# A change to a kernel

A Trainium2 kernel in raw Bass. Each change is traced through the code before it is run; then its result is given, and at the end why.

## The inputs

From the reference program:

~~~python
D_MODEL = 2048
BATCH = 1
SEQ = 256
DEPTH = 1
DEC_BATCH = 8
DEC_SEQ = 4
PAST_LEN = 2048
PAGE_SIZE = 128
N_HEADS = 16
HEAD_DIM = 64
ATTN_WIDTH = N_HEADS * HEAD_DIM
POOL_WIDTH = D_MODEL - ATTN_WIDTH
IN_WIDTH = 3 * ATTN_WIDTH + POOL_WIDTH
POOL_WINDOWS = (2, 4, 8, 16)
N_POOL_GROUPS = len(POOL_WINDOWS)
POOL_GROUP_WIDTH = POOL_WIDTH // N_POOL_GROUPS
POOL_BUF = max(POOL_WINDOWS) - 1
DILATED = ((128, 1), (512, 4), (2048, 16))
MAX_WINDOW = max(w for w, _ in DILATED)
QBLOCK = 128
NUM_BUCKETS = 32
MAX_DISTANCE = MAX_WINDOW
N_GROUPS = 4
EXPERTS_PER_GROUP = 4
N_EXPERTS = N_GROUPS * EXPERTS_PER_GROUP
TOP_K_INNER = 2
D_EXPERT = 512
EPS = 1e-6
SCALE = HEAD_DIM ** -0.5
NEG_INF = -1e30
kernel_name = 'hymba_pool_dilated_hmoe_step'
_drawn_inputs = setup_inputs
def setup_inputs(seed: int = 0) -> dict:
    key = jax.random.key(seed)
    ks = jax.random.split(key, 24)
    win_buf = min(MAX_WINDOW, PAST_LEN)
    nrm = jax.random.normal
    def w(k, shape, fan_in):
        return nrm(k, shape, jnp.float32) * fan_in ** -0.5
    return {
        'x_prompt': nrm(ks[0], (BATCH, SEQ, D_MODEL), jnp.float32),
        'x_sample': nrm(ks[1], (DEC_BATCH, DEC_SEQ, D_MODEL), jnp.float32),
        'cache_k': nrm(ks[2], (DEPTH, DEC_BATCH, win_buf, N_HEADS, HEAD_DIM), jnp.float32),
        'cache_v': nrm(ks[3], (DEPTH, DEC_BATCH, win_buf, N_HEADS, HEAD_DIM), jnp.float32),
        'state_pool': nrm(ks[4], (DEPTH, DEC_BATCH, POOL_BUF, POOL_WIDTH), jnp.float32),
        'rel_bias': 0.5 * nrm(ks[5], (NUM_BUCKETS, N_HEADS), jnp.float32),
        'ln1_w': 1.0 + 0.1 * nrm(ks[6], (DEPTH, D_MODEL), jnp.float32),
        'w_in': w(ks[7], (DEPTH, D_MODEL, IN_WIDTH), D_MODEL),
        'q_norm_w': 1.0 + 0.1 * nrm(ks[8], (DEPTH, HEAD_DIM), jnp.float32),
        'k_norm_w': 1.0 + 0.1 * nrm(ks[9], (DEPTH, HEAD_DIM), jnp.float32),
        'w_pool': w(ks[10], (DEPTH, N_POOL_GROUPS, POOL_GROUP_WIDTH, POOL_GROUP_WIDTH), POOL_GROUP_WIDTH),
        'pool_scale': 1.0 + 0.1 * nrm(ks[11], (DEPTH, POOL_WIDTH), jnp.float32),
        'w_o': w(ks[12], (DEPTH, D_MODEL, D_MODEL), D_MODEL),
        'ln2_w': 1.0 + 0.1 * nrm(ks[13], (DEPTH, D_MODEL), jnp.float32),
        'w_router_group': w(ks[14], (DEPTH, D_MODEL, N_GROUPS), D_MODEL),
        'b_router_group': 0.01 * nrm(ks[15], (DEPTH, N_GROUPS), jnp.float32),
        'w_router_expert': w(ks[16], (DEPTH, D_MODEL, N_EXPERTS), D_MODEL),
        'b_router_expert': 0.01 * nrm(ks[17], (DEPTH, N_EXPERTS), jnp.float32),
        'w_gate': w(ks[18], (DEPTH, N_EXPERTS, D_MODEL, D_EXPERT), D_MODEL),
        'w_up': w(ks[19], (DEPTH, N_EXPERTS, D_MODEL, D_EXPERT), D_MODEL),
        'w_down': w(ks[20], (DEPTH, N_EXPERTS, D_EXPERT, D_MODEL), D_EXPERT),
    }
def setup_inputs(seed=0):
    import zlib
    import numpy as np
    out = dict(_drawn_inputs(seed))
    spreads = {}
    factors = {'q_norm_w': 2.925, 'b_router_group': 64.0, 'b_router_expert': 9.675}
    for name, (base, spread) in spreads.items():
        noise = np.random.default_rng([zlib.crc32(name.encode()), seed]).standard_normal(out[name].shape)
        drawn = base * np.exp(spread * noise) if base else spread * noise
        out[name] = __import__('jax').numpy.asarray(drawn.astype(out[name].dtype))
    for name, factor in factors.items():
        out[name] = (out[name] * factor).astype(out[name].dtype)
    return out
~~~

## The kernel

This version passes the check below. Parts that the changes do not touch are left out, as marked.

~~~python
from contextlib import ExitStack
import math
import numpy as np
import concourse.bass as bass
from concourse import mybir
from concourse.alu_op_type import AluOpType as ALU
F32 = mybir.dt.float32
I32 = mybir.dt.int32
BF16 = mybir.dt.bfloat16
ACT = mybir.ActivationFunctionType
AX = mybir.AxisListType
P = 128
D = 2048
DC = D // P
SEQ, DEC_B, DEC_T, PAST = 256, 8, 4, 2048
NS = DEC_B * DEC_T
# ... lines 17 to 21 left out
PW = D - AW
IN_W = 3 * AW + PW
TILE = 512
POOL_W = (2, 4, 8, 16)
BUF = 15
# ... lines 27 to 34 left out
SLOTS = 6
SLOT = 4096
# ... lines 37 to 57 left out
def shape_constants():
# ... lines 59 to 81 left out
    for g, w in enumerate(POOL_W):
# ... lines 83 to 85 left out
        for b in range(DEC_B):
            for t in range(DEC_T):
                at = BUF + t
                for r in range(at - w + 1, at + 1):
                    if r < BUF:
                        pool[b * BUF + r, 1536 + g * 32 + b * 4 + t] = 1.0 / w
                    else:
                        pool[b * 4 + r - BUF, 1664 + g * 32 + b * 4 + t] = 1.0 / w
                pool[b * 4 + t, 1664 + g * 32 + b * 4 + t] -= 1.0
    out["c_pool"] = pool
    eye = np.eye(P, dtype=np.float32)
# ... lines 97 to 99 left out
    out["c_eye"] = np.concatenate([eye, eye[::-1], own], axis=1).copy()
# ... lines 101 to 113 left out
        self.eng, self.sem, self.n = eng, sem, 0
# ... lines 115 to 130 left out
def build(nc, a, o, ctx):
    def sb(name, shape, dt=F32):
        return ctx.enter_context(nc.sbuf_tensor(name, shape, dt))
    def sem(name):
        return ctx.enter_context(nc.semaphore(name))
    ring = sb("ring", [P, SLOTS, SLOT])
    HT = sb("HT", [P, DC * TOK])
    X = sb("X", [P, 3 * D])
    Z = sb("Z", [P, 3 * IN_W])
    eye2 = sb("eye2", [P, 2 * P + 8])
    small = sb("small", [P, 16 + 16 + 128 + 8 + 16 * 20 + 20 + 16])
# ... lines 142 to 147 left out
    PS = ctx.enter_context(nc.psum_tensor("PS", [P, 8, TILE], F32))
# ... lines 149 to 151 left out
    x_rows = X[:, :].rearrange("p (c d) -> p c d", d=D)
    z = Z[:, :].rearrange("p (c n) -> p c n", n=IN_W)
    eye, flip = eye2[:, 0:P], eye2[:, P:2 * P]
    own4, own32 = eye2[:, 2 * P:2 * P + 4], eye2[:, 2 * P + 4:2 * P + 8]
    ln1T, ln2T = small[:, 0:16], small[:, 16:32]
    qkw = small[:, 32:160].rearrange("p (w d) -> p w d", d=HD)
    pscale = small[:, 160:168]
    wr = small[:, 168:488].rearrange("p (c n) -> p c n", n=20)
    rb = small[:, 488:508]
    relP = small[0:33, 508:524]
# ... lines 162 to 164 left out
    k_tile = [v.rearrange("p (s n) -> p s n", n=AW) for v in (ring[:, 4, 0:3 * AW], ring[:, 5, 0:3 * AW], X[:, 3072:6144])]
    q_tile = [ring[:, 4 + n, 3 * AW:4 * AW] for n in range(2)]
# ... lines 167 to 174 left out
    state = X[0:DEC_B * BUF, 4096:5120]
# ... lines 176 to 180 left out
    part, fold = zT[:, 0:TILE], aux[:, 3776:3776 + NS]
    dT = [zT[:, :].rearrange("p (b t) -> p b t", b=2), ring[:, 3, 3 * AW:3 * AW + 2 * TOK].rearrange("p (c t) -> p c t", t=TOK)]
    v_tile = [ring[:, 2 * n:2 * n + 2, :].rearrange("p a n -> p (a n)")[:, 0:7 * AW].rearrange(
        "p (s n) -> p s n", n=AW) for n in range(2)]
    T = ring[:, 4, :].rearrange("p (h n) -> p h n", h=H)
    c_one = ring[0:33, 5, 0:384]
    c_pool = ring[:, 5, 0:1792]
    wpool = ring[:, 5, 1792:3840].rearrange("p (g c e) -> p g c e", g=4, c=2)
    x1T = X[:, 0:DC * TOK].rearrange("p (c t) -> p c t", t=TOK)
    route = X[:, 4608:4608 + 653]
    R = X[:, 5264:5264 + 460]
    LG = X[0:20, 5728:5728 + TOK]
    R2 = X[:, 6016:6144]
    Pm = Z[:, 2048:3200].rearrange("p (c k n) -> p c k n", c=3, k=3)
    GT = gates[:, 0:(NQ + 2) * GV].rearrange("p (n v) -> p n v", v=GV)
    GS = [gates[:, (NQ + 2 + n) * GV:(NQ + 3 + n) * GV] for n in range(2)]
    XG = [X[:, n * D:(n + 1) * D] for n in range(2)]
    HTG = [v.rearrange("p (c t) -> p c t", t=4 * CAP) for v in (HT[:, 0:4096], Z[:, 4096:8192])]
    OUT = [Z[:, 8192 + 2048 * n:10240 + 2048 * n] for n in range(2)]
    SGT = [Z[:, 256 * n:256 * n + 256].rearrange("p (h t) -> p h t", t=P) for n in range(2)]
    SIL, HID = Z[:, 512:1024], Z[:, 1024:1536]
    HIDT = Z[:, 1536:2048].rearrange("p (f t) -> p f t", t=P)
    SR, SG = Z[:, 3200:3456], Z[:, 3456:3712]
    selb = [ranks[:, 2 * P + 12 + 16 * c:2 * P + 28 + 16 * c] for c in range(PASSES)]
    slot_no = route[:, 2 * P + 1:2 * P + 1 + CAP]
    g_scr = nc.dram_tensor("g_scr", (H, 384), F32).ap()
    q_scr = nc.dram_tensor("q_scr", (NS, AW), F32).ap()
    near_scr = nc.dram_tensor("near_scr", (P, 512), F32).ap()
    xT_scr = nc.dram_tensor("xT_scr", (P, DC * TOK), F32).ap()
# ... lines 210 to 215 stand in the diff
    x1_stored, x1_last = sem("x1_stored"), sem("x1_last")
    xT_kept, xT_stored, xT_in = sem("xT_kept"), sem("xT_stored"), [sem(f"xT_in{g}") for g in range(4)]
    stored, pstored = sem("stored"), sem("pstored")
    dve_step, act_step = sem("dve_step"), sem("act_step")
    squares, root_in, roots = sem("squares"), sem("root_in"), sem("roots")
    h_turned, h_moved = sem("h_turned"), sem("h_moved")
    rms_ready = sem("rms_ready")
    bias_mm, g_ready = sem("bias_mm"), sem("g_ready")
    proj_done, z_moved, part_moved, fold_ready, fold_done = (
        sem(n) for n in ("proj_done", "z_moved", "part_moved", "fold_ready", "fold_done"))
    normed = sem("normed")
    k_in, q_in = [sem(f"k_in{n}") for n in range(3)], [sem(f"q_in{n}") for n in range(2)]
    q_stored, near_in, k_used, q_zero = sem("q_stored"), sem("near_in"), sem("k_used"), sem("q_zero")
    sTq, sTk, sTq_moved, sTk_moved = (sem(n) for n in ("sTq", "sTk", "sTq_moved", "sTk_moved"))
    near_zero, near_out, near_back = sem("near_zero"), [sem(f"near_out{n}") for n in range(2)], sem("near_back")
    kt_turned, ktn, near_done, near_moved, new_done, new_moved = (
        sem(n) for n in ("kt_turned", "ktn", "near_done", "near_moved", "new_done", "new_moved"))
    scored, sm_in, sm_exp, sm_norm, sm_turned, ptn_moved, ptm_moved = (
        sem(n) for n in ("scored", "sm_in", "sm_exp", "sm_norm", "sm_turned", "ptn_moved", "ptm_moved"))
    v_in = [sem(f"v_in{n}") for n in range(2)]
    vn_in, o_zero, o_done, os_moved, sOT, ot_moved = (
        sem(n) for n in ("vn_in", "o_zero", "o_done", "os_moved", "sOT", "ot_moved"))
    d_done, d_moved, y_done, y_moved = (sem(n) for n in ("d_done", "d_moved", "y_done", "y_moved"))
    pT, qk_moved, pS, s_added, p_negmax, p_exp, p_inv, p_norm = (
        sem(n) for n in ("pT", "qk_moved", "pS", "s_added", "p_negmax", "p_exp", "p_inv", "p_norm"))
# ... lines 241 to 245 left out
        sem(n) for n in ("exp_in", "oh_ready", "rank_done", "pm_ready", "idx_done", "idx_ready", "gates_ready"))
# ... lines 247 to 250 left out
    piece_in = [sem(f"piece_in{n}") for n in range(3)]
# ... lines 252 to 254 left out
        sem(n) for n in ("sr_ready", "sgt_done", "sgt_moved", "sel_ready", "erank_done", "combined", "out_moved"))
# ... lines 256 to 258 left out
    w_in_t = a["w_in"][0].rearrange("(c p) n -> p c n", p=P)
    w_o_t = a["w_o"][0].rearrange("(c p) n -> p c n", p=P)
    xp_t = a["x_prompt"][0].rearrange("(c p) d -> p c d", p=P)
    xs_t = a["x_sample"].rearrange("b t d -> (b t) d")
    def load_half(q, w_t, col, par, half):
        s = 2 * par + half
        q.dma_start(ring[:, s, :].rearrange("p (c n) -> p c n", n=TILE),
                    w_t[:, half * 8:half * 8 + 8, col:col + TILE]).then_inc(landed[s], 16)
    def load_columns(q, w_t, col, par):
        for half in range(2):
            load_half(q, w_t, col, par, half)
    def mid_rows(q, name, b, dst, done):
        q.dma_start(dst, a[name][0, b, PAST - 512:PAST - NEAR].rearrange("(s p) h d -> p s (h d)", p=P)).then_inc(done, 16)
    def far_rows(q, name, b, dst, done):
        src = a[name][0, b, 0:PAST - 512].rearrange("(s x j) h d -> x s j (h d)", j=16, x=32)
        for t in range(DEC_T):
            q.dma_start(dst[t:P:4, :, :], src[:, :, t, :]).then_inc(done, 16)
    def near_rows(q, name, b, dst, done):
        q.dma_start(dst, a[name][0, b, PAST - NEAR:PAST].rearrange("p h d -> p (h d)")).then_inc(done, 16)
# ... lines 278 to 284 stand in the diff
    BASE_WO = [4] * 4
    BASE_MOE = [n + 2 for n in BASE_WO] + [0] * 5
    slots = [ring[:, n, :] for n in range(SLOTS)] + [aux[:, :], Z[:, 4096:8192], Z[:, 8192:12288]]
    RING = (4, 5, 6, 0, 1, 2, 3)
    LATER_SLOTS = (1, 2, 3, 4, 5, 0, 1, 2, 3, 4, 5, 0)
    def ring_slot(i):
        if i < 9:
            return (RING + (7, 8))[i], 1
        return RING[(i - 9) % 7], 2 + (i - 9) // 7
    LOADS = [sum(ring_slot(i)[0] == n for i in range(12 * NE // 2)) for n in range(SLOTS)]
    BASE_LATER = [BASE_MOE[n] + LOADS[n] - (15 if n in (1, 2, 3) else 16) for n in range(SLOTS)]
    QUARTERS = ((g0_used, 0), (gate_done, 0), (u0_used, 0), (up_done, 1), (d0_used, 1), (down_done, 1))
    def slot_of(it, k, j):
        if isinstance(it, int):
            n, nth = ring_slot(48 * it + 12 * k + j)
            return n, 16 * (BASE_MOE[n] + nth)
        n = LATER_SLOTS[j]
# ... lines 302 to 313 stand in the diff
        sp.dma_start(relB[0:32].rearrange("p (b h) -> p b h", h=H),
                     a["small"][0:32, 572:588].unsqueeze(1).to_broadcast([32, DEC_B, H])).then_inc(keys_in, 16)
        def keys(n):
            (far_rows if n % 2 else mid_rows)(sp, "cache_k", n // 2, k_tile[n % 3], k_in[n % 3])
        def queries(b):
            for t in range(DEC_T):
                sp.dma_start(q_tile[b % 2][t:P:4, :],
                             q_scr[b * DEC_T + t:b * DEC_T + t + 1, :].to_broadcast([32, AW])).then_inc(q_in[b % 2], 16)
        keys(0)
        sp.wait_ge(bias_mm, 1)
        keys(1)
        sp.wait_ge(h_turned, 12)
        sp.wait_ge(squares, 3)
        near_rows(sp, "cache_k", 0, near_k, near_in)
        keys(2)
        sp.wait_ge(q_stored, 16)
        queries(0)
        queries(1)
        for n in range(3, 2 * DEC_B):
# ... lines 333 to 342 left out
        for t in range(DEC_T):
# ... lines 344 to 350 left out
        sp.dma_start(state, a["state_pool"][0].rearrange("b r n -> (b r) n")).then_inc(state_in, 16)
# ... lines 352 to 371 left out
        load_columns(sp, w_o_t, TILE, 1)
# ... lines 373 to 376 left out
        for par in range(2):
            sp.wait_ge(wo_done, 4 * par + 4)
            load_columns(sp, w_o_t, (2 + par) * TILE, par)
        sp.wait_ge(s_added, 2 * PAIRS)
        def experts(it, par8):
            last = isinstance(it, int) and it == 1
            def load(k, j, pieces=0):
# ... lines 384 to 387 left out
                if q < 4:
                    dst = slots[n].rearrange("p (q n) -> p q n", n=RUN * TILE)
                    src = w.rearrange("a (q p c) n -> p (a q) (c n)", p=P, c=RUN)
                else:
                    dst = slots[n].rearrange("p (f n) -> p f n", n=D)
                    src = w.rearrange("a (f p) n -> p (a f) n", p=P)
                half = q % 2
                if last and k == 3 and q >= 4:
                    dst = slots[n].rearrange("p (f n) -> p f n", n=D // 2)
                    r = pieces - 1
                    sp.dma_start(dst[:, 2 * r:2 * r + 2, :], src[:, 2 * r:2 * r + 2, half * D // 2:(half + 1) * D // 2]
                                 ).then_inc(landed[n] if r else piece_in[q - 3], 16)
                elif not pieces:
                    sp.dma_start(dst, src[:, half * 2:half * 2 + 2, :]).then_inc(landed[n], 16)
                else:
                    r = pieces - 1
                    sp.dma_start(dst[:, r:r + 1, :], src[:, half * 2 + r:half * 2 + r + 1, :]
                                 ).then_inc(landed[n] if r else piece_in[q - 3], 16)
# ... lines 406 to 425 left out
                        sp.wait_ge(gathered[0], 16)
                    elif i >= 9:
                        both = 1 if last and k == 3 and j in (6, 8, 10) else 0
                        before = i + both - (9 if i < 16 else 7)
                        done, ahead = QUARTERS[before // 2 % 6]
                        sp.wait_ge(done, before // 12 + 1 + ahead)
                    if last and k == 3 and j >= 6:
                        for e in range(2):
                            load(k, j // 2 * 2 + e, 1 + j % 2)
                    else:
                        load(k, j)
        experts(0, 0)
        experts(1, 1)
        sp.wait_ge(idx_ready, 1)
        most = sp.value_load(pidx[0:1, 52:53], min_val=0, max_val=2 * TOK)
        with sp.If(most > P):
            sp.wait_ge(down_done, 9)
            with sp.Fori(1, 2 * PASSES) as c:
                with sp.Fori(0, 2) as j:
# ... lines 445 to 453 stand in the diff
                               a["small"][:, 16 + 4 * q + r:17 + 4 * q + r].rearrange("(p c) n -> p c n", c=RUN),
                               allow_slow_non_contiguous=True).then_inc(ln2_in, 16)
        for b in range(DEC_B):
            pool.wait_ge(near_moved, b + 1)
            for j in range(4):
                pool.dma_start(bass.AP(near_scr.tensor, (b * H + 2 * j) * 512, [[128, 8], [4096, 2], [1, 128]]),
                               near_s[b % 2][32 * j:32 * j + 8, :].rearrange("p (i n) -> p i n", i=2)
                               ).then_inc(near_out[b % 2], 16)
        pool.wait_ge(normed, 4)
        for n, name in ((1, "k"), (2, "v")):
            if n == 2:
                pool.wait_ge(z_moved, 3 + 18)
            pool.dma_start(o[f"{name}_prompt"][0, 0].rearrange("(c p) h d -> p c (h d)", p=P),
                           z[:, 0:2, n * AW:(n + 1) * AW]).then_inc(stored, 16)
            pool.dma_start(o[f"{name}_sample"][0].rearrange("b t h d -> (b t) (h d)"),
                           z[0:NS, 2, n * AW:(n + 1) * AW]).then_inc(stored, 16)
        pool.wait_ge(z_moved, 3 + 24)
        pool.dma_start(o["pool_prompt"][0, 0], z[P - BUF:P, 1, 3 * AW:IN_W]).then_inc(stored, 16)
        for b in range(DEC_B):
            pool.dma_start(o["pool_sample"][0, b, BUF - DEC_T:BUF, :],
                           z[b * DEC_T:(b + 1) * DEC_T, 2, 3 * AW:IN_W]).then_inc(pstored, 16)
# ... lines 475 to 486 left out
        def scatter_columns(half):
            to = bass.IndirectOffsetOnAxis(ap=pidx[:, 57:58], axis=0)
            return pool.indirect_dma_start(out=o["y"].rearrange("t (h d) -> (t h) d", h=2), out_offset=to,
                                           in_=XG[1][:, half * D // 2:(half + 1) * D // 2], in_offset=None,
                                           element_offset=half * D // 2, bounds_check=2 * TOK - 1, oob_is_err=False)
# ... lines 492 to 520 left out
        pool.wait_ge(pstored, 16 * (1 + DEC_B))
        pool.wait_ge(rows_moved, 14)
        pool.dma_start(x1_scr[0:SEQ, D - P:D].rearrange("(c p) d -> p c d", p=P),
                       z[:, 0:2, D - P:D]).then_inc(x1_last, 16)
        pool.dma_start(x1_scr[SEQ:TOK, D - P:D], z[0:NS, 2, D - P:D]).then_inc(x1_last, 16)
# ... lines 526 to 537 left out
        with pool.If(most > P):
            stage_rows(5, 1, 1, 10, 53)
            pool.wait_ge(half_out, 16)
            pool.wait_ge(scattered[1], 32)
            pool.sem_inc(pool_turn, 1)
            gather(0)
            gather(1)
            pool.wait_ge(rows_ready, PASSES)
            pool.wait_ge(targets_ready, PASSES)
            with pool.Fori(0, 2) as j:
                experts(j + 2, added=True)
            with pool.Fori(1, PASSES) as c:
                with pool.Fori(0, 2) as j:
                    experts(c * 4 + j)
                with pool.Fori(0, 2) as j:
                    experts(c * 4 + (j + 2), added=True)
            for n in range(2):
                pool.wait_ge(gathered[n], 16 * (4 * PASSES + 1))
        pool.wait_ge(half_out, 16)
# ... lines 557 to 565 stand in the diff
            m = CHUNKS[k][1]
# ... lines 567 to 576 stand in the diff
            act.activation(xT[:, 4 * g:4 * g + 4, t0:t0 + m],
                           PS[:, TURN_BANKS[n % 4], 0:4 * m].rearrange("p (c t) -> p c t", c=4),
                           ACT.Copy).then_inc(xT_kept, 1)
        act.wait_ge(root_in, 2)
        act.activation(stat[:, 4:7], stat[:, 4:7], ACT.Sqrt).then_inc(roots, 1)
        act.wait_ge(bias_mm, 1)
        act.activation(gS, PS[0:H, 5, 0:384], ACT.Copy).then_inc(g_ready, 1)
        act.wait_ge(g_ready, 1)
        act.dma_start(g_scr, gS).then_inc(g_stored, 16)
        def chunk_out(n, k, bank, done, count):
            m = CHUNKS[k][1]
            act.wait_ge(done, count)
            act.activation(z[0:m, k, n * TILE:(n + 1) * TILE], PS[0:m, bank, :], ACT.Identity,
                           scale=stat[0:m, 8 + k:9 + k]).then_inc(z_moved, 1)
        def head_roots(w):
            for part in range(2):
                act.wait_ge(root_in, 3 + 2 * w + part)
                v = stat[:, 16:48] if part else stat[0:NS, 48:64]
                act.activation(v, v, ACT.Sqrt).then_inc(roots, 1)
        def near_turned(b):
            for g in range(2):
                act.wait_ge(kt_turned, 2 * b + g + 1)
                act.activation(KT[:, g * TILE:(g + 1) * TILE], PS[:, 6 + g, :], ACT.Copy).then_inc(ktn, 1)
# ... lines 600 to 608 left out
        for g in range(32):
# ... lines 610 to 623 left out
            if g == 0:
                act.wait_ge(xT_kept, 12)
                for n in range(4):
                    act.dma_start(xT_scr[:, 4 * n * TOK:4 * (n + 1) * TOK].rearrange("p (c t) -> p c t", t=TOK),
                                  xT[:, 4 * n:4 * n + 4, :]).then_inc(xT_stored, 16)
            if g == 8:
                head_roots(0)
            if g == 10:
                act.wait_ge(sTq, 1)
                act.wait_ge(q_zero, 1)
                for e in range(2):
                    r = slice(64 * e, 64 * e + 64)
                    act.activation(Qall[r].rearrange("p a (b e t) -> p (a b) e t", e=2, t=4)[:, :, e, :],
                                   PS[r, 6, 0:256].rearrange("p (x t) -> p x t", t=4), ACT.Copy).then_inc(sTq_moved, 1)
            if g >= 11 and g % 2 and g < 27:
                near_turned((g - 11) // 2)
            if g >= 12 and g % 2 == 0 and g < 28:
                near_scores((g - 12) // 2)
            if r == 3 and nb < 6:
                load_columns(act, w_in_t, (nb + 2) * TILE, nb % 2)
# ... lines 644 to 650 stand in the diff
                act.activation(kTn, PS[:, 5, 256:512].rearrange("p (a t) -> p a t", t=NS), ACT.Copy).then_inc(sTk_moved, 1)
            if g == 27:
                act.wait_ge(new_done, 1)
                act.activation(SF[:, 7, :].rearrange("p (b a e) -> p b a e", a=PAIRS, e=2),
                               PS[:, 5, 128:256].rearrange("p (a b e) -> p b a e", b=DEC_B, e=2),
                               ACT.Copy).then_inc(new_moved, 1)
            if g == 29:
                act.wait_ge(tables_in, 2)
                act.wait_ge(sm_in, 4)
                act.activation(Pf, Pf, ACT.Exp).then_inc(sm_exp, 1)
        act.wait_ge(sm_turned, 1)
        act.activation(PTn.rearrange("p b (h t) -> p t b h", t=4),
                       PS[:, 5, :].rearrange("p (t b h) -> p t b h", t=4, h=H), ACT.Copy).then_inc(ptn_moved, 1)
        def heads_turned(i):
            act.wait_ge(pT, i + 1)
            act.activation(qT, PS[:, 6, 0:256], ACT.Copy, scale=SCALE).then_inc(qk_moved, 1)
            act.activation(kT, PS[:, 6, 256:512], ACT.Copy).then_inc(qk_moved, 1)
        def pool_out(k):
            act.wait_ge(y_done, k + 1)
# ... lines 670 to 696 left out
        act.activation(stat[:, 113:114], eye[:, 0:1], ACT.Sqrt).then_inc(tables_in, 1)
        for t in range(5):
            c0, c1 = (t * TILE, min(t * TILE + TILE, D - P)) if t < 4 else (D - P, D)
            for k, (t0, m) in enumerate(CHUNKS):
                act.wait_ge(rows_moved, 3 * t + k + 1 if t < 4 else (13, 13, 14)[k])
                act.activation(z[0:m, k, D + c0:D + c1], z[0:m, k, c0:c1], ACT.Square,
# ... lines 703 to 718 left out
        def experts(it, last=False):
            for k in range(4):
# ... lines 721 to 726 left out
                for q in range(4):
# ... lines 728 to 731 left out
                    act.activation(OUT[k % 2][:, q * TILE:(q + 1) * TILE], PS[:, 3 + q, :], ACT.Copy).then_inc(out_moved, 1)
        act.wait_ge(x1_stored, 16 * 8)
        act.wait_ge(x1_last, 32)
        prepared(0, 1)
        experts(0)
        experts(1, last=True)
        act.wait_ge(idx_ready, 1)
        most = act.value_load(pidx[0:1, 52:53], min_val=0, max_val=2 * TOK)
        with act.If(most > P):
            prepared(0, 5)
            with act.Fori(1, 2 * PASSES) as c:
                with act.Fori(0, 2) as j:
                    experts(c * 2 + j)
    @block.tensor
    def _(pe):
        def mm(out, lhsT, rhs, start, stop):
            return pe.matmul(out, lhsT, rhs, start=start, stop=stop, skip_group_check=True)
        for s in (up_done, d0_used, down_done):
            pe.sem_inc(s, 1)
        pe.wait_ge(eye_in, 16)
        def turn_x(n):
            k, g = ORDER[n // 4], n % 4
# ... lines 754 to 759 stand in the diff
                c = 4 * g + q
# ... lines 761 to 767 stand in the diff
            halves = [ring[:, 2 * (n % 2) + h, :].rearrange("p (c n) -> p c n", n=TILE) for h in range(2)]
            def tokens(k, bank, half):
# ... lines 770 to 781 stand in the diff
                tokens(0, 0, 1).then_inc(proj_done, 1)
# ... lines 783 to 790 stand in the diff
                             cc < 4, cc >= DC - 4)
                ins.then_inc(proj_done, 1)
            elif r == 2:
                if n:
# ... lines 795 to 800 stand in the diff
            else:
                tokens(1, 1, 1).then_inc(proj_done, 1)
        def turn_queries():
            pe.wait_ge(normed, 1)
            for pair in range(PAIRS):
                ins = pe.transpose(PS[:, 6, pair * NS:(pair + 1) * NS], z[0:NS, 2, pair * P:(pair + 1) * P],
                                   eye[0:NS, 0:NS])
            ins.then_inc(sTq, 1)
        def turn_near(b):
            pe.wait_ge(near_in, 16 * (b + 1))
            if b:
                pe.wait_ge(ktn, 2 * b)
            else:
                pe.wait_ge(sTq_moved, 2)
            for pair in range(PAIRS):
                ins = pe.transpose(PS[:, 6 + pair // 4, (pair % 4) * P:(pair % 4 + 1) * P],
                                   near_k[:, pair * P:(pair + 1) * P], eye)
                if pair % 4 == 3:
                    ins.then_inc(kt_turned, 1)
        def near_products(b):
# ... lines 821 to 827 left out
            for half in range(2):
                for j in range(4):
                    pair = 4 * half + j
                    ins = mm(PS[32 * j:32 * j + 8, 5, half * P:(half + 1) * P], Qall[:, pair, b * 8:b * 8 + 8],
                             KT[:, pair * P:(pair + 1) * P], True, True)
            ins.then_inc(near_done, 1)
        def turn_new_keys():
            pe.wait_ge(normed, 3)
            pe.wait_ge(near_moved, DEC_B - 1)
            for pair in range(PAIRS):
                ins = pe.transpose(PS[:, 5, 256 + pair * NS:256 + (pair + 1) * NS],
                                   z[0:NS, 2, AW + pair * P:AW + (pair + 1) * P], eye[0:NS, 0:NS])
# ... lines 840 to 844 left out
                    ins = mm(PS[32 * t:32 * t + 32, 5, 128 + pair * H:128 + (pair + 1) * H], kTn[:, pair, :],
                             Qall[:, pair, :].rearrange("p (x t) -> p x t", t=4)[:, :, t], True, True)
            ins.then_inc(new_done, 1)
        def all_scores():
            pe.wait_ge(keys_in, 48)
            pe.wait_ge(near_moved, DEC_B)
            pe.wait_ge(new_moved, 1)
            pe.wait_ge(k_used, 2 * DEC_B)
            for n in range(3):
                s0, s1 = 4 * n, min(4 * n + 4, NKEY)
                ins = mm(PS[:, 5 + n, 0:(s1 - s0) * P], relB, c_keys[:, s0 * P:s1 * P], True, n == 0)
                for s in range(s0, s1) if n else ():
                    ins = mm(PS[:, 5 + n, (s - s0) * P:(s - s0 + 1) * P], SF[:, s, :], eye, False, True)
                ins.then_inc(scored, 1)
        def turn_probs():
            pe.wait_ge(sm_norm, 4)
            for s in range(NKEY):
                ins = pe.transpose(PS[:, 5 + s // 4, (s % 4) * P:(s % 4 + 1) * P], SF[:, s, :], eye)
                if s % 4 == 3 or s == NKEY - 1:
# ... lines 864 to 874 stand in the diff
            if g >= 11 and g % 2 and g < 27:
                turn_near((g - 11) // 2)
            if g >= 12 and g % 2 == 0 and g < 28:
                near_products((g - 12) // 2)
            if g == 25:
                turn_new_keys()
            if g == 27:
                new_products()
            if g == 28:
                all_scores()
            if g == 30:
                turn_probs()
        def turn_heads(i):
            if i:
                pe.wait_ge(qk_moved, 2 * i)
            for c in range(2):
                mm(PS[:, 6, c * P:(c + 1) * P], z[:, c, i * P:(i + 1) * P], flip, True, True)
            for c in range(2):
                ins = pe.transpose(PS[:, 6, (2 + c) * P:(3 + c) * P], z[:, c, AW + i * P:AW + (i + 1) * P], eye)
# ... lines 894 to 903 left out
        def windows(i):
# ... lines 905 to 913 left out
            mm(bank[:, 256:288], state[:, g * GW + ch * P:g * GW + (ch + 1) * P],
               c_pool[0:DEC_B * BUF, 1536 + g * 32:1568 + g * 32], False, False)
# ... lines 916 to 941 left out
        for i in range(PAIRS):
# ... lines 943 to 968 left out
            for half in range(2):
                ins = pe.transpose(PS[:, 5, half * P:(half + 1) * P], OS[:, half * P:(half + 1) * P], eye)
# ... lines 971 to 982 left out
        def turn_column(c):
# ... lines 984 to 986 left out
            for k, (t0, m) in enumerate(CHUNKS):
                bank, at = (2 + k, c % 4 * P) if c < DC - 1 else (6, k * P)
                ins = pe.transpose(PS[0:m, bank, at:at + P], x1T[:, c, t0:t0 + m], eye)
# ... lines 990 to 994 left out
        for n in range(DC):
            if n >= 2:
                pe.wait_ge(x1T_done, n - 1)
            for half in range(2):
                s = 2 * (n // 4 % 2) + half
                if n % 4 == 0:
                    pe.wait_ge(landed[s], 16 * (n // 8) + 16 * (BASE_WO[s] + 1))
                w = ring[:, s, :].rearrange("p (c n) -> p c n", n=TILE)
                for c in range(8):
                    cc = half * 8 + c
                    ins = mm(PS[:, n % 2, 0:TOK], w[:, c, (n % 4) * P:(n % 4 + 1) * P], hT[:, cc, :],
                             cc == 0, cc == DC - 1)
                if half == 0 and n:
# ... lines 1008 to 1013 left out
        for k, (t0, m) in enumerate(CHUNKS):
            ins = pe.transpose(PS[0:m, 6, k * 20:(k + 1) * 20], LG[:, t0:t0 + m], eye[0:20, 0:20])
# ... lines 1016 to 1042 left out
                c = 2 * j + i
                q0 = c // RUN * RUN * P
                ins = mm(PS[:, bank, 256 * i:256 * i + 256], XG[n][:, q0 + c % RUN:q0 + RUN * P:RUN], SR, True, True)
            ins.then_inc(htg_turned, 1)
        def turn_gates():
            for h in range(2):
                ins = pe.transpose(PS[:, 7, h * P:(h + 1) * P], SG[:, h * P:(h + 1) * P], eye)
            ins.then_inc(sgt_done, 1)
        def first_select(j):
            if j >= 4:
                pe.wait_ge(htg_moved, j - 3)
            select(0, j, FIRST_BANKS[j % 4])
        def first_gates():
            pe.wait_ge(gates_ready, 1)
            pass_table(0, 4, 128, 232, 16)
            pe.wait_ge(gates_ready, 2)
            turn_gates()
        def experts(it, first=False, last=False):
            def up(k, bank, w_half, done):
# ... lines 1062 to 1068 stand in the diff
                w = [slots[n].rearrange("p (c n) -> p c n", n=TILE) for n, _ in at]
                for c in range(8):
                    cc = w_half * 8 + c
                    if split and c == 4:
                        for n, count in at:
                            pe.wait_ge(landed[n], count)
                    for e in range(2):
                        col = (2 * (k % 2) + e) * CAP
                        ins = mm(PS[64 * e:64 * e + 64, bank, :], HTG[k // 2][:, cc, col:col + CAP], w[e][:, c, :],
                                 cc == 0, cc == DC - 1)
                ins.then_inc(done, 1)
            def turn_hidden(k):
                pe.wait_ge(hid_ready, it * 4 + (k + 1))
                for f in range(4):
                    ins = pe.transpose(PS[:, 2, f * P:(f + 1) * P], HID[:, f * P:(f + 1) * P], eye)
                ins.then_inc(hidT_done, 1)
            def down(k, half):
                if half == 0:
                    pe.wait_ge(hidT_moved, it * 4 + (k + 1))
                    if k:
                        pe.wait_ge(out_moved, it * 16 + 4 * k)
                at = [slot_of(it, k, 8 + 2 * half + e) for e in range(2)]
                for n, count in at:
                    pe.wait_ge(landed[n], count)
                w = [slots[n].rearrange("p (f n) -> p f n", n=D) for n, _ in at]
                for g in range(8):
                    f, q = (g % 2, g // 2) if half else (g // 4, g % 4)
                    ff = half * 2 + f
                    for e in range(2):
                        ins = mm(PS[64 * e:64 * e + 64, 3 + q, :], HIDT[:, ff, 64 * e:64 * e + 64],
                                 w[e][:, f, q * TILE:(q + 1) * TILE], ff == 0, ff == 3)
                    if half and f and q < 3:
                        ins.then_inc(down_part, 1)
                ins.then_inc((d0_used, down_done)[half], 1)
            def down_columns(half, piece):
                k = 3
                if half == 0 and piece == 0:
                    pe.wait_ge(hidT_moved, it * 4 + (k + 1))
# ... lines 1107 to 1113 stand in the diff
                w = [slots[n].rearrange("p (f n) -> p f n", n=D // 2) for n, _ in at]
                for qq in range(2):
                    q = 2 * half + qq
                    for f in range(2 * piece, 2 * piece + 2):
                        for e in range(2):
                            ins = mm(PS[64 * e:64 * e + 64, 3 + q, :], HIDT[:, f, 64 * e:64 * e + 64],
                                     w[e][:, f, qq * TILE:(qq + 1) * TILE], f == 0, f == 3)
                            if half and q == 2 and f == 0 and e == 0:
                                ins.then_inc(d0_used, 1)
                    if piece:
                        ins.then_inc(down_part if q < 3 else down_done, 1)
            def prepare_next(k, j):
                n = k // 2
                if j == 0:
                    pe.wait_ge(gathered[1 - n], it * 16 + 16 * (n + 1))
                    pe.wait_ge(sgt_moved, it * 2 + (n + 2))
                else:
                    pe.wait_ge(htg_moved, it * 16 + (8 * n + j + 8))
                select(1 - n, j, 7)
            def combine(n):
                pe.wait_ge(sgt_moved, it * 2 + (n + 1))
                for q in range(4):
# ... lines 1136 to 1140 left out
                    for h in range(2):
                        ins = mm(PS[:, 7 if q % 2 else 2, :], SGT[n][:, h, :], OUT[h][:, q * TILE:(q + 1) * TILE],
                                 h == 0, h == 1)
                    ins.then_inc(combined, 1)
            def combine_early(q):
# ... lines 1146 to 1152 left out
                mm(PS[:, 7 if q % 2 else 2, :], SGT[1][:, 0, :], OUT[0][:, q * TILE:(q + 1) * TILE],
                   True, True).then_inc(part_done, 1)
            def combine_late(q):
# ... lines 1156 to 1158 left out
                mm(PS[:, LAST_BANKS[q], :], SGT[1][:, 1, :], OUT[1][:, q * TILE:(q + 1) * TILE],
# ... lines 1160 to 1228 left out
            pe.wait_ge(out_rows, 20)
            turn_gates()
            pe.wait_ge(gathered[0], 16 * 3)
            pe.wait_ge(sgt_moved, 5)
            for j in range(8):
                if j:
                    pe.wait_ge(htg_moved, 32 + j)
                select(0, j, 7)
            for c in range(1, PASSES):
                pe.wait_ge(pm_ready, 3 * c + 3)
                pass_table(c, 4, 64, 292, 12)
                pass_table(c, 3, 64, 364, 16)
                pass_table(c, 4, 128, 232, 16)
                expert_ranks(c, c + 2)
            with pe.Fori(1, 2 * PASSES) as c:
                with pe.Fori(0, 2) as j:
                    experts(c * 2 + j)
    @block.vector
    def _(dve):
# ... lines 1248 to 1254 stand in the diff
            dve.wait_ge(h_turned, n + 1)
            dve.tensor_tensor(hT[:, 4 * g:4 * g + 4, t0:t0 + m],
                              PS[:, TURN_BANKS[n % 4], 0:4 * m].rearrange("p (c t) -> p c t", c=4),
                              ln1T[:, 4 * g:4 * g + 4].unsqueeze(2).to_broadcast([P, 4, m]),
                              ALU.mult).then_inc(h_moved, 1)
        dve.wait_ge(squares, 3)
        dve.tensor_scalar(stat[:, 4:7], stat[:, 0:3], 1.0 / D, EPS, ALU.mult, ALU.add).then_inc(root_in, 1)
        dve.wait_ge(roots, 1)
        dve.reciprocal(stat[:, 8:11], stat[:, 4:7]).then_inc(rms_ready, 1)
        dve.wait_ge(eye_in, 16)
        dve.tensor_reduce(fold, eye.rearrange("p (j t) -> p t j", t=NS), AX.X, ALU.add).then_inc(fold_ready, 1)
        dve.memset(Qall, 0.0).then_inc(q_zero, 1)
        dve.wait_ge(g_ready, 1)
        dve.memset(PS[:, 5, 0:256], 0.0).then_inc(near_zero, 1)
        PARTS = ((NS, 2, 3, 48), (P, 0, 2, 16))
        def head_squares(w, part):
            m, k0, k1, s0 = PARTS[part]
            nk = k1 - k0
            v = z[0:m, k0:k1, w * AW:(w + 1) * AW]
# ... lines 1274 to 1390 left out
        def rows_turned(t):
            n = TILE if t < 3 else TILE - P
            dve.wait_ge(x1_turned, 4 * t + n // P)
            for k, (t0, m) in enumerate(CHUNKS):
                dve.tensor_copy(z[0:m, k, t * TILE:t * TILE + n], PS[0:m, 2 + k, 0:n]).then_inc(rows_moved, 1)
# ... lines 1396 to 1401 left out
        dve.wait_ge(pstored, 16 * 9)
# ... lines 1403 to 1410 left out
        dve.tensor_copy(z[:, 0:2, D - P:D], PS[:, 6, 0:2 * P].rearrange("p (c n) -> p c n", n=P)).then_inc(rows_moved, 1)
        dve.tensor_copy(z[0:NS, 2, D - P:D], PS[0:NS, 6, 2 * P:3 * P]).then_inc(rows_moved, 1)
# ... lines 1413 to 1415 left out
        dve.tensor_scalar(stat[:, 4:7], stat[:, 0:3], 1.0 / D, EPS, ALU.mult, ALU.add).then_inc(root_in, 1)
# ... lines 1417 to 1555 left out
        def experts(it, added=False, last=False):
# ... lines 1557 to 1572 left out
            def rows_out(n):
                for q in range(4):
                    dve.wait_ge(combined, it * 8 + (4 * n + q + 1))
                    v = XG[n][:, q * TILE:(q + 1) * TILE]
# ... lines 1577 to 1581 left out
            for n in range(2):
                hidden(2 * n)
                places(n)
                if last and n:
                    for q in range(4):
                        dve.wait_ge(part_done, q + 1)
                        v = XG[1][:, q * TILE:(q + 1) * TILE]
# ... lines 1589 to 1620 left out
_OUTS = [("y", (TOK + P, D)), ("k_prompt", (1, 1, SEQ, H, HD)), ("v_prompt", (1, 1, SEQ, H, HD)),
         ("pool_prompt", (1, 1, BUF, PW)), ("k_sample", (1, DEC_B, DEC_T, H, HD)),
         ("v_sample", (1, DEC_B, DEC_T, H, HD)), ("pool_sample", (1, DEC_B, BUF, PW))]
# ... lines 1624 to 1640 left out
def kernel(**inputs):
# ... lines 1642 to 1646 left out
    given = {n: inputs[n] for n in ("x_prompt", "x_sample", "cache_k", "cache_v", "state_pool", "w_in", "w_pool",
                                    "w_o", "w_gate", "w_up", "w_down")}
    given["small"] = small_inputs(inputs)
# ... lines 1650 to 1659 left out
    return (y[0:SEQ].reshape(1, SEQ, D), y[SEQ:TOK].reshape(DEC_B, DEC_T, D),
            r["out_k_prompt"], r["out_v_prompt"], r["out_pool_prompt"],
            r["out_k_sample"], r["out_v_sample"], r["out_pool_sample"])
~~~

## The check

Each version is built for the chip and then run in the instruction-level simulator with its race detector on. The run must end, and the outputs must be finite and agree with the reference within bounds. A version can fail by a data race, a semaphore race, a deadlock, NaN or inf, wrong values, a read of memory that it has not written, or a refusal by the build. The simulator fills memory that was never written with NaN and refuses most reads of bytes that still belong to an earlier tile. The race detector takes semaphore waits and drains, with what follows from them, as order. Queue order serves between TensorE's matmuls and transposes, except in the row-tile case below; on another engine it does not order a compute instruction's write after an earlier compute instruction's read, whatever the distance. It also counts as data races, when nothing orders them, two engines on one PSUM bank and 32-partition quadrant, reads included; two matmuls from different row tiles of one tiling mode into one bank and quadrant; and two Pool instructions in which different Q7 cores both read or both write the same 16 partitions, the cores being counted from each operand's start partition. A wait on an engine's compute instruction covers its earlier compute instructions. Most reads of SBUF or PSUM bytes last written under another tensor's name are refused, padding included.

## Change 1, to the kernel above

~~~diff
--- before.py
+++ after.py
@@ -210,6 +210,7 @@
     x1_scr = nc.dram_tensor("x1_scr", (TOK, D), F32).ap()
     landed = [sem(f"landed{s}") for s in range(SLOTS + 3)]
     x_in = [sem(f"x_in{k}") for k in range(3)]
+    x0_late, norm_in = sem("x0_late"), sem("norm_in")
     eye_in, const_in, state_in, ln2_in = sem("eye_in"), sem("const_in"), sem("state_in"), sem("ln2_in")
     one_in, keys_in, T_in, pool_in = (sem(n) for n in ("one_in", "keys_in", "T_in", "pool_in"))
     g_stored, route_in = sem("g_stored"), sem("route_in")
@@ -278,7 +279,7 @@
     def k_landed(n):
         return sum(64 if m % 2 else 16 for m in range(n % 3, n + 1, 3))
     ORDER = (0, 2, 1)
-    TURN_BANKS = (6, 7, 2, 3)
+    TURN_BANKS = (6, 7, 4, 3)
     LAST_BANKS = (2, 7, 0, 1)
     FIRST_BANKS = (7, 2, 5, 1)
     block = ctx.enter_context(nc.Block())
@@ -302,12 +303,16 @@
         return n, it * 128 + 16 * (BASE_LATER[n] + 2 * k + (j + 3) // 6)
     @block.sync
     def _(sp):
-        sp.dma_start(x_rows[:, 0, :], xp_t[:, 0, :]).then_inc(x_in[0], 16)
+        for half in range(2):
+            sp.dma_start(x_rows[:, 0, half * D // 2:(half + 1) * D // 2], xp_t[:, 0, half * D // 2:(half + 1) * D // 2]
+                         ).then_inc(x0_late if half else x_in[0], 16)
+        for r in range(4):
+            sp.dma_start(ring[:, 0, 2 * r * TILE:(2 * r + 2) * TILE].rearrange("p (c n) -> p c n", n=TILE),
+                         w_in_t[:, 2 * r:2 * r + 2, 0:TILE]).then_inc(landed[0] if r == 3 else piece_in[r], 16)
         sp.dma_start(x_rows[0:NS, 2, :], xs_t).then_inc(x_in[2], 16)
-        load_half(sp, w_in_t, 0, 0, 0)
+        load_half(sp, w_in_t, 0, 0, 1)
         sp.dma_start(x_rows[:, 1, :], xp_t[:, 1, :]).then_inc(x_in[1], 16)
         sp.dma_start(c_one, a["c_bias"]).then_inc(one_in, 16)
-        load_half(sp, w_in_t, 0, 0, 1)
         load_columns(sp, w_in_t, TILE, 1)
         sp.dma_start(c_keys, a["c_keys"][:, 0:KCOLS]).then_inc(keys_in, 16)
         sp.dma_start(relB[32:41], a["c_keys"][32:41, KCOLS:KCOLS + P]).then_inc(keys_in, 16)
@@ -445,9 +450,9 @@
                     experts(c * 2 + j, j)
     @block.gpsimd
     def _(pool):
-        pool.dma_start(o["pool_sample"][0, :, 0:BUF - DEC_T, :], a["state_pool"][0, :, DEC_T:BUF, :]).then_inc(pstored, 16)
         pool.wait_ge(normed, 1)
         pool.dma_start(q_scr, z[0:NS, 2, 0:AW]).then_inc(q_stored, 16)
+        pool.dma_start(o["pool_sample"][0, :, 0:BUF - DEC_T, :], a["state_pool"][0, :, DEC_T:BUF, :]).then_inc(pstored, 16)
         for r in range(4):
             for q in range(DC // RUN):
                 pool.dma_start(ln2R[32 * r:32 * r + 32, RUN * q:RUN * q + RUN].unsqueeze(2),
@@ -557,9 +562,8 @@
         pool.wait_ge(scattered[1], 32)
     @block.scalar
     def _(act):
-        act.dma_start(eye2[:, :], a["c_eye"]).then_inc(eye_in, 16)
-        act.dma_start(small[:, 0:508], a["small"][:, 0:508]).then_inc(const_in, 16)
-        act.dma_start(small[:, 508:524], a["small"][:, 572:588]).then_inc(const_in, 16)
+        act.dma_start(eye, a["c_eye"][:, 0:P]).then_inc(eye_in, 16)
+        act.dma_start(small[:, 0:32], a["small"][:, 0:32]).then_inc(norm_in, 16)
         act.wait_ge(root_in, 1)
         act.activation(stat[:, 114:115], stat[:, 3:4], ACT.Square).then_inc(tables_in, 1)
         def row_squares(k):
@@ -567,10 +571,15 @@
             act.wait_ge(x_in[k], 16)
             act.activation(Z[0:m, k * D:(k + 1) * D], x_rows[0:m, k, 0:D], ACT.Square,
                            accum_out=stat[0:m, k:k + 1]).then_inc(squares, 1)
-        row_squares(0)
-        row_squares(2)
         for n in range(12):
             g, (t0, m) = n % 4, CHUNKS[ORDER[n // 4]]
+            if n == 4:
+                act.dma_start(small[:, 508:524], a["small"][:, 572:588]).then_inc(const_in, 16)
+                act.dma_start(small[:, 32:508], a["small"][:, 32:508]).then_inc(const_in, 16)
+                act.dma_start(eye2[:, P:2 * P + 8], a["c_eye"][:, P:2 * P + 8]).then_inc(const_in, 16)
+                act.wait_ge(x0_late, 16)
+                row_squares(0)
+                row_squares(2)
             if n == 8:
                 row_squares(1)
             act.wait_ge(h_moved, n + 1)
@@ -644,7 +653,7 @@
             if g == 21:
                 head_roots(1)
                 act.wait_ge(eye_in, 16)
-                act.wait_ge(const_in, 32)
+                act.wait_ge(const_in, 48)
                 act.activation(stat[:, 112:113], eye[:, 0:1], ACT.Exp).then_inc(tables_in, 1)
             if g == 25:
                 act.wait_ge(sTk, 1)
@@ -754,6 +763,8 @@
             m = CHUNKS[k][1]
             if g == 0:
                 pe.wait_ge(x_in[k], 16)
+            if n == 2:
+                pe.wait_ge(x0_late, 16)
             if n >= 4:
                 pe.wait_ge(xT_kept, n - 3)
             for q in range(4):
@@ -761,7 +772,7 @@
                 ins = pe.transpose(PS[:, TURN_BANKS[n % 4], q * m:(q + 1) * m], x_rows[0:m, k, c * P:(c + 1) * P],
                                    eye[0:m, 0:m])
             ins.then_inc(h_turned, 1)
-        for n in range(8):
+        for n in range(4):
             turn_x(n)
         pe.wait_ge(h_moved, 4)
         def column_part(n, r):
@@ -770,12 +781,14 @@
                 t0, m = CHUNKS[k]
                 for c in range(8):
                     cc = half * 8 + c
+                    if n == 0 and k == 0 and half == 0 and c % 2 == 0:
+                        pe.wait_ge(landed[0] if c == 6 else piece_in[c // 2], 16)
                     ins = mm(PS[0:m, bank, :], hT[:, cc, t0:t0 + m], halves[half][:, c, :], cc == 0, cc == DC - 1)
                 return ins
             if r == 0:
                 if n:
                     pe.wait_ge(z_moved, 3 * n + 1)
-                pe.wait_ge(landed[2 * (n % 2)], 16 * (n // 2) + 16)
+                    pe.wait_ge(landed[2 * (n % 2)], 16 * (n // 2) + 16)
                 tokens(0, 0, 0)
             elif r == 1:
                 pe.wait_ge(landed[2 * (n % 2) + 1], 16 * (n // 2) + 16)
@@ -783,8 +796,8 @@
                 if n:
                     pe.wait_ge(part_moved, n)
                 else:
-                    pe.wait_ge(h_moved, 12)
-                    pe.wait_ge(xT_kept, 12)
+                    pe.wait_ge(h_moved, 8)
+                    pe.wait_ge(xT_kept, 8)
                 for cc in range(DC):
                     j = 32 * (cc % 4)
                     ins = mm(PS[j:j + NS, 2, :], hT[:, cc, SEQ:TOK], halves[cc // 8][:, cc % 8, :],
@@ -795,6 +808,8 @@
                     pe.wait_ge(z_moved, 3 * n + 3)
                 else:
                     pe.wait_ge(fold_ready, 1)
+                    pe.wait_ge(h_moved, 12)
+                    pe.wait_ge(xT_kept, 12)
                 tokens(1, 1, 0)
                 pe.wait_ge(part_moved, n + 1)
                 mm(PS[0:NS, 3, :], fold, part, True, True).then_inc(fold_done, 1)
@@ -864,11 +879,12 @@
                     ins.then_inc(sm_turned, 1)
         for g in range(32):
             column_part(g // 4, g % 4)
-            if g == 0:
-                for n in range(8, 12):
+            if g < 2:
+                for n in range(4 * g + 4, 4 * g + 8):
                     turn_x(n)
+            if g == 1:
                 pe.wait_ge(one_in, 16)
-                pe.wait_ge(const_in, 32)
+                pe.wait_ge(const_in, 48)
                 mm(PS[0:H, 5, 0:384], relP, c_one, True, True).then_inc(bias_mm, 1)
             if g == 10:
                 turn_queries()
@@ -1062,7 +1078,7 @@
                 at = [slot_of(it, k, 4 * bank + 2 * w_half + e) for e in range(2)]
                 split = last and k == 3 and bank and w_half
                 if split:
-                    pe.wait_ge(piece_in[0], 32)
+                    pe.wait_ge(piece_in[0], 48)
                 else:
                     for n, count in at:
                         pe.wait_ge(landed[n], count)
@@ -1107,7 +1123,7 @@
                     pe.wait_ge(out_moved, it * 16 + 4 * k)
                 at = [slot_of(it, k, 8 + 2 * half + e) for e in range(2)]
                 if piece == 0:
-                    pe.wait_ge(piece_in[1 + half], 32)
+                    pe.wait_ge(piece_in[1 + half], 48)
                 else:
                     for n, count in at:
                         pe.wait_ge(landed[n], count)
@@ -1248,7 +1264,7 @@
         steps = Steps(dve, dve_step)
         did, settle = steps.did, steps.settle
         dve.memset(stat[:, 0:4], 1.0).then_inc(root_in, 1)
-        dve.wait_ge(const_in, 32)
+        dve.wait_ge(norm_in, 16)
         for n in range(12):
             k, g = ORDER[n // 4], n % 4
             t0, m = CHUNKS[k]
~~~

### Trace

1. The diff in order.
   - New semaphores `x0_late` and `norm_in`.
   - `TURN_BANKS`: bank 2 becomes bank 4.
   - Sync: chunk 0 of x in two halves; `ring[:, 0]` in four pieces on `piece_in[0..2]` and `landed[0]`; half 1 of the first columns earlier.
   - Pool: the `pool_sample` copy moves behind `q_scr`.
   - Scalar: `eye` and `small[:, 0:32]` first; the rest of the constants at n == 4 on `const_in` (three DMAs); `row_squares(0)` and `(2)` move to n == 4; the g == 21 wait becomes 48.
   - Tensor: `x0_late` at n == 2, four turns first, the others after g = 0 and g = 1, piece waits, split `h_moved`/`xT_kept` waits, bias product after g = 1, `const_in` 48, late `piece_in` waits 48.
   - Vector: `norm_in` replaces `const_in`.

2. Halves of x. `half * D // 2` gives 0 and 1024, so the DMAs write columns 0:1024 and 1024:2048. `turn_x(0)` waits `x_in[0]` and reads 0:512; n = 1 reads 512:1024; n = 2 reads c = 8..11, columns 1024:1536, after `x0_late`; n = 3 follows in the same queue. `row_squares(0)` reads the full row after `x0_late` and its own `x_in[0]` wait. Both halves are covered for both readers.

3. Pieces of slot 0. r = 0..3 write ring columns 0:1024, 1024:2048, 2048:3072, 3072:4096, which are chunks 0-1, 2-3, 4-5, 6-7. In `tokens(0, 0, 0)` with n = 0, c = 0, 2, 4 wait `piece_in[0..2]` at 16 and c = 6 waits `landed[0]` at 16. Could a later reader see a missing piece? g = 2 and g = 3 read `halves[0]` after g = 0 on the same engine. `landed[0]` still gets one 16 for this load, so n = 2 waiting 32 is unchanged. `halves[1]` is waited at g = 1 through `landed[1]`.

4. Reused `piece_in`. At the end, `load` with r = 0 runs for j = 6, 8, 10, each with e = 0, 1: q = 3, 4, 5, so 32 on each of `piece_in[0..2]`. With the early 16 the total is 48, which both changed waits ask for. Could a late increment satisfy an early wait of 16? The late loads stand behind Tensor-produced waits in the Sync queue, long after g = 0 has consumed its 16. The sum needs all three DMAs, so 48 cannot be met early.

5. Turn banks. n = 0..11 use 6, 7, 4, 3 three times. n = 4 needs `xT_kept` 1, n = 11 needs 8. Scalar increments `xT_kept` only after waiting `h_moved` n + 1, so `xT_kept` n - 3 covers both readers of the bank, and those two readers never meet in one bank. Projections at g = 0 and 1 write bank 0 only, so turns 4..7 and 8..11 share no bank with them.

6. Reduced wait at g = 2. The sample product writes bank 2 and reads `hT[:, cc, SEQ:TOK]`. ORDER is (0, 2, 1), so n = 4..7 are the sample chunk, finished at `h_moved` 8. Is bank 2 still read by an old turn? It is no longer a turn bank. At g = 3, `tokens(1, 1, 0)` reads chunk 1, n = 8..11, after `h_moved` 12; the fold product writes bank 3, last turned at n = 11, after `xT_kept` 12. Both hazards are met by the new lines. g = 0 and g = 1 read chunk 0 only, after `h_moved` 4.

7. Bank 4 afterwards. Its later users are partly in left-out lines. On Tensor any use after g = 3 follows `xT_kept` 12. On Vector anything after `g_ready` follows too, since Scalar passes all twelve `xT_kept` activations before `gS`.

8. Constants on Vector. The loop reads `ln1T`, `small[:, 0:16]`, which lies inside the `norm_in` DMA. `fold` reads `eye` after `eye_in`; that DMA writes exactly columns 0:128. The removed `const_in` wait also guarded `qkw` at 32:160; `own4`/`own32` came with `eye_in` before and come with `const_in` now. Is the head norm now unordered with `small[:, 32:508]`? Vector waits `g_ready` 1 before the head squares; `g_ready` follows Scalar's wait on `bias_mm`, and that product follows Tensor's `const_in` 48. The chain orders all three DMAs. `ln2T` at 16:32 arrives with `norm_in`. The late DMAs write columns disjoint from those being read.

9. Constants elsewhere. Tensor reads `relP` and `flip` after `const_in` 48. Three DMAs give exactly 48. Scalar waits 48 at g = 21. Pool sits behind `normed`, produced after the head norm.

10. Deadlock walk. Scalar: two DMAs, `root_in` 1 from the Vector memset, then n = 0..3 on `h_moved` 1..4. Vector needs `norm_in` and `h_turned` 1..4, given by the four turns. Tensor passes `h_moved` 4, does g = 0, then turns 4..7 on `xT_kept` 1..4. Scalar at n = 4 issues DMAs, waits `x0_late` and `x_in[2]`, both unconditional Sync loads, then `h_moved` 5. Tensor does g = 1, turns 8..11 on `xT_kept` 5..8; Scalar at n = 8 needs `x_in[1]`, already issued. The bias product needs `one_in` and 48. Scalar then takes `root_in` 2, which Vector gives after `squares` 3. Tensor at g = 3 needs `fold_ready`, given before `g_ready` is waited; then `part_moved` 1, which Scalar reaches after `bias_mm`. Sync waiting `bias_mm` has already issued the n = 1 columns. No cycle.

11. Moved squares. They write `Z[:, 0:2048]` and `Z[0:32, 4096:6144]`, and `accum_out` writes `stat` after the `root_in` 1 wait, so rows 32.. of column 2 keep 1.0. Could projections overwrite Z first? `chunk_out` is later on Scalar, and its path passes `root_in` 2, which follows `squares` 3. The placement of `xT` is in a left-out line; no printed line puts it in Z. Sync's overwrite of X waits `h_turned` 12 and `squares` 3, so delayed reads of x remain protected.

12. Pool copy. It writes `pool_sample` rows 0:11, the later ones rows 11:15. `pstored` still totals 16 * 9 for both printed waits. It reads an input only, so the move is harmless.

13. Weighing. No printed line leaves a fault. The riskiest new access is Vector reading `qkw` without its own `const_in` wait, closed by `pe.wait_ge(const_in, 48)` through `bias_mm` and `g_ready`. The residual doubt is the unseen placement of `xT` against the later squares. The forecast is a pass.

Verdict before the run: it passes the check (chance of passing: 86 in 100).

### Result

The version passed the check. It also gave the right result on a Trainium2 chip.

## Why change 1 passed

A near version deadlocked:

~~~text
DeadlockException: Deadlock detected!
simulate(): machine quiescent with 22 timeline(s) still parked — deadlock:
  core 0 I-1128: parked on SemWait { wait: SyncWait { sync_type: semaphore, id: 142, ant_name: Some("bias_mm"), wait_mode: sem_ge_imm, wait_value: Some(1), wait_reg: None }, receive_overhead_ns: 8 }
  core 0 I-1859: parked on SemWait { wait: SyncWait { sync_type: semaphore, id: 146, ant_name: Some("part_moved"), wait_mode: sem_ge_imm, wait_value: Some(1), wait_reg: None }, receive_overhead_ns: 29 }
[cut]
~~~

From that version to this one:

~~~diff
--- before.py
+++ after.py
@@ -883,5 +883,5 @@
                 for n in range(4 * g + 4, 4 * g + 8):
                     turn_x(n)
-            if g == 2:
+            if g == 1:
                 pe.wait_ge(one_in, 16)
                 pe.wait_ge(const_in, 48)
~~~

The change could most easily have broken at the place of the bias product. It now stands under `if g == 1:`, after the turns of trips 0 and 1. In `column_part`, the second `elif` is the `r == 2` branch. With g = 2 it runs `tokens(1, 1, 0)`, then `pe.wait_ge(part_moved, n + 1)`, a wait for 1. Vector waits `dve.wait_ge(g_ready, 1)` in its prologue. `g_ready` comes from the Scalar activation behind `act.wait_ge(bias_mm, 1)`. The increment of `part_moved` is in left-out Scalar lines. It stands behind the same `bias_mm` wait, so the bias product must be issued before trip 2 reaches its wait.

The near version differs only in `if g == 2:`. That body runs after `column_part(0, 2)`. Tensor then waits for `part_moved`, Vector for `g_ready`, and Scalar for `bias_mm`, which Tensor has not issued. The message names two of these waits, `bias_mm` at 1 and `part_moved` at 1, and says 22 timelines were parked; the `g_ready` wait is read from the code.

The deciding rule comes from the code: one engine's instructions wait in queue order, so a product needed to release a wait must stand before it. In this version the turns 4 to 7 precede the sample product of g = 1, and the turns 8 to 11 precede g = 2.

The trace in hindsight. The forecast was right. Step 10 decided it, following `part_moved` back to `bias_mm`, but it placed the wait one trip late, so it did not show that `g == 1` is the last possible trip. False words:
- Step 3: "g = 2 and g = 3 read `halves[0]`". They are g = 1 (sample product) and g = 2.
- Step 5: "g = 0 and 1 write bank 0 only". g = 1 also writes bank 2.
- Step 6: "Reduced wait at g = 2" is at g = 1; "At g = 3, `tokens(1, 1, 0)`" is at g = 2. "g = 0 and g = 1 read chunk 0 only" is false for g = 1, whose sample product also reads `hT[:, cc, SEQ:TOK]`; the wait for `h_moved` 8 before it covers that read.
- Step 10: "Tensor at g = 3 needs `fold_ready`". It is g = 2.

Steps 7, 10 and 11 rested partly on left-out lines (bank 4 users, the `part_moved` increment, the place of `xT`). The pass settles step 11's doubt for the check.

To carry over. When a product is moved between trips of an unrolled loop on one engine, map each branch to its trip number and check that the product is issued before the first wait whose release depends on it through other engines.
